# A change to a kernel

A Trainium2 kernel in Tile. Each change is traced through the code before it is run; then its result is given, and at the end why.

## The inputs

From the reference program:

~~~python
D_MODEL = 1024
BATCH = 1
SEQ = 1024
DEPTH = 1
DEC_BATCH = 8
DEC_SEQ = 4
PAST_LEN = 8192
PAGE_SIZE = 128
EPS = 1e-6
A_HEADS = D_MODEL // 256
A_DK = 128
A_DV = 128
A_QK_W = A_HEADS * A_DK
A_V_W = A_HEADS * A_DV
A_CONV = 4
A_CONV_CH = 2 * A_QK_W + A_V_W
A_CHUNK = 64
A_IN = A_CONV_CH + A_V_W + 2 * A_HEADS
B_N = 64
B_HEADS = D_MODEL // 128
B_W = B_HEADS * B_N
B_DECAY_LORA = 64
B_AAA_LORA = 64
B_GATE_LORA = 128
B_LN_EPS = 64e-5
B_IN = 3 * B_W + B_DECAY_LORA + B_AAA_LORA + B_GATE_LORA
C_WIDTH = D_MODEL // 2
C_BLOCKS = 8
C_BLOCK = C_WIDTH // C_BLOCKS
C_CONV = 4
C_POW = 8.0
C_IN = 2 * C_WIDTH
N_BRANCH = 3
BRANCH_W = A_V_W
G_IN = N_BRANCH * D_MODEL
N_IN = A_IN + B_IN + C_IN + G_IN
D_FF = 4 * D_MODEL
kernel_name = 'hybrid_gdn_rwkv7_rglru_decode_step'
_first_inputs = setup_inputs
_narrow_inputs = setup_inputs
~~~

The reference program's inputs, by name, type and shape:

~~~text
x_prompt: float32 [1, 1024, 1024]
x_sample: float32 [8, 4, 1024]
state_a_S: float32 [1, 8, 4, 128, 128]
state_a_conv: float32 [1, 8, 3, 1536]
state_b_S: float32 [1, 8, 8, 64, 64]
state_b_shift: float32 [1, 8, 1, 1792]
state_c_h: float32 [1, 8, 512]
state_c_conv: float32 [1, 8, 3, 512]
norm1_g: float32 [1, 1024]
w_in: float32 [1, 1024, 7944]
a_conv_w: float32 [1, 4, 1536]
a_A_log: float32 [1, 4]
a_dt_bias: float32 [1, 4]
a_norm_g: float32 [1, 128]
b_mu: float32 [1, 1792]
b_w0: float32 [1, 512]
b_w_up: float32 [1, 64, 512]
b_a0: float32 [1, 512]
b_a_up: float32 [1, 64, 512]
b_g_up: float32 [1, 128, 512]
b_k_k: float32 [1, 512]
b_k_a: float32 [1, 512]
b_r_k: float32 [1, 8, 64]
b_ln_w: float32 [1, 512]
b_ln_b: float32 [1, 512]
c_conv_w: float32 [1, 4, 512]
c_conv_b: float32 [1, 512]
c_wa: float32 [1, 8, 64, 64]
c_ba: float32 [1, 512]
c_wx: float32 [1, 8, 64, 64]
c_bx: float32 [1, 512]
c_L: float32 [1, 512]
w_branch: float32 [1, 3, 512, 1024]
w_out: float32 [1, 1024, 1024]
norm2_g: float32 [1, 1024]
w_up: float32 [1, 1024, 4096]
w_down: float32 [1, 4096, 1024]
final_norm_g: float32 [1024]
~~~

## The kernel

This version passes the check below. Parts that the changes do not touch are left out, as marked.

~~~python
from contextlib import ExitStack
import numpy as np
import concourse.bass as bass
import concourse.tile as tile
from concourse import mybir
F32 = mybir.dt.float32
F32R = mybir.dt.float32r
I32 = mybir.dt.int32
AXX = mybir.AxisListType.X
AF = mybir.ActivationFunctionType
ALU = mybir.AluOpType
PSUM = bass.MemoryType.PSUM
D = 1024
T0 = 1024
NB = 8
NS = 4
TS = NB * NS
# ... lines 18 to 21 left out
SEG = 256
EPS = 1e-6
GN_EPS = 64e-5
DECAY_C = float(np.exp(-0.5))
# ... lines 26 to 67 left out
NP_ = _pcols()
# ... lines 69 to 73 left out
def _consts():
# ... lines 75 to 91 left out
    lo = (q[:, None] // 16 % 2 == 1) & (c32[None, :] // 16 == 0)
# ... lines 93 to 130 left out
def pack(i):
# ... lines 132 to 143 left out
    P = np.zeros((128, NP_), np.float32)
# ... lines 145 to 172 left out
    lo = np.zeros((128, 3, 512), np.float32)
# ... lines 174 to 201 left out
def unpack(r):
    y = r["yT"].transpose(2, 1, 0).reshape(NT, D)
    ac = r["o_ac"].transpose(2, 1, 0).reshape(27, 1536)
    bs = r["o_bs"].transpose(2, 1, 0).reshape(9, 1792)
    ch = r["o_ch"].transpose(2, 1, 0).reshape(9, 512)
# ... lines 207 to 216 left out
class K:
# ... lines 218 to 220 left out
        self.V, self.A, self.P, self.T, self.S = (tc.nc.vector, tc.nc.scalar, tc.nc.gpsimd, tc.nc.tensor, tc.nc.sync)
        self.n = 0
        self.lo_eng = tc.nc.vector
    def pool(self, name, bufs=1, side=None, psum=False):
# ... lines 225 to 230 left out
    def tile(self, pool, shape, tag, bufs=None, dt=F32):
        self.n += 1
        kw = {} if bufs is None else {"bufs": bufs}
        return pool.tile(list(shape), dt, name=f"{tag}_{self.n}", tag=tag, **kw)
    def c(self, name, rows=128):
        if name in self.fill:
            return self.fill[name][:rows]
        o, n = CCOL[name]
        return self.con[:rows, o:o + n]
    def p(self, name, k=0):
        o, _ = PCOL[name]
        return self.par[:, o + k:o + k + 1]
    def d(self, name, k=0):
        t = self.der[name]
        return t[:, k:k + 1]
    def weights(self, src):
        his, los = [], []
        for q in range(2):
# ... lines 249 to 251 left out
            lo = self.tile(self.wp, [128, 4, 128], "wlo", self.wb[1], F32R)
# ... lines 253 to 259 left out
    def mm3(self, ps, whi, wlo, xhi, xlo, ks, start, stop):
        T = self.T
# ... lines 262 to 267 left out
    def gemm(self, src, xhi, xlo, evac, order=((0, 0), (1, 0), (0, 1), (1, 1), (2, 0), (2, 1))):
        hi, lo = self.weights(src)
# ... lines 270 to 278 left out
    def gemm_half(self, src, xhi, xlo, evac, groups=range(NG)):
        hi, lo = self.weights(src)
# ... lines 281 to 289 left out
    def padded(self, name, hist, state, tag, bufs, gemm=None):
# ... lines 291 to 309 left out
def build(tc, ap):
    nc = tc.nc
    with ExitStack() as ctx:
        k = K(tc, ctx, ap)
        V, A, P, T, S = k.V, k.A, k.P, k.T, k.S
# ... lines 315 to 318 left out
        k.pr = pr_cm.__enter__()
# ... lines 320 to 325 left out
        k.par = cp.tile([128, NP_], F32, name="par")
# ... lines 327 to 332 left out
        scr = {}
        scr["y"] = tc.dram_tile([3, 4, 128, NT], F32, name="scr_y")
        scr["t"] = tc.dram_tile([3, 8, 128, NT], F32, name="scr_t")
        zwb, zwa = 1 + T0 + NB * 5, 3 + T0 + NB * 7
        scr["l"] = tc.dram_tile([128, 2, NT], F32, name="scr_l")
        scr["zb"] = [tc.dram_tile([128, 3, zwb], F32, name=f"scr_zb{s}") for s in range(4)]
# ... lines 339 to 355 left out
        with k.pool("n1", side="right") as np_:
# ... lines 357 to 375 left out
                        (V if e == "V" else P).tensor_tensor(out=sq, in0=xg[:, j], in1=xg[:, j], op=ALU.mult)
# ... lines 377 to 410 left out
            def start_gemm(g):
                for i, nm in enumerate(START):
                    ps = k.gps()
                    hi, lo = wts[nm]
# ... lines 415 to 428 left out
        def par(name):
            o, n = PCOL[name]
            return k.par[:, o:o + n]
        V.tensor_scalar(out=der("omu", 14), in0=par("bmu"), scalar1=-1.0, scalar2=1.0, op0=ALU.mult, op1=ALU.add)
        V.tensor_scalar(out=der("hw0", 4), in0=par("bw0"), scalar1=0.5, scalar2=None, op0=ALU.mult)
        V.tensor_scalar(out=der("ha0", 4), in0=par("ba0"), scalar1=0.5, scalar2=None, op0=ALU.mult)
        V.tensor_scalar(out=der("hang", 1), in0=par("ang"), scalar1=0.5, scalar2=None, op0=ALU.mult)
        V.tensor_scalar(out=der("oka", 4), in0=par("bka"), scalar1=-1.0, scalar2=1.0, op0=ALU.mult, op1=ALU.add)
        V.tensor_scalar(out=der("hba", 4), in0=par("cba"), scalar1=0.5, scalar2=None, op0=ALU.mult)
        V.tensor_scalar(out=der("hbx", 4), in0=par("cbx"), scalar1=0.5, scalar2=None, op0=ALU.mult)
        t1, t2 = der("t1", 4), der("t2", 4)
        A.activation(out=t1, in_=par("cL"), func=AF.Abs)
        A.activation(out=t1, in_=t1, func=AF.Exp, scale=-1.0)
        A.activation(out=t1, in_=t1, func=AF.Ln, bias=k.c("one"))
        V.tensor_scalar(out=t2, in0=par("cL"), scalar1=-1.0, scalar2=0.0, op0=ALU.mult, op1=ALU.max)
        V.tensor_tensor(out=t1, in0=t1, in1=t2, op=ALU.add)
        V.tensor_scalar(out=der("cs", 4), in0=t1, scalar1=-4.0, scalar2=None, op0=ALU.mult)
        V.tensor_scalar(out=der("ncs", 4), in0=t1, scalar1=4.0, scalar2=None, op0=ALU.mult)
        A.activation(out=der("nea", 1), in_=par("alog"), func=AF.Exp)
        V.tensor_scalar(out=k.der["nea"], in0=k.der["nea"], scalar1=-1.0, scalar2=None, op0=ALU.mult)
        mp_cm = k.pool("bc", side="right")
        mp = mp_cm.__enter__()
        ps_cm = k.pool("pseq", psum=True)
        pq = ps_cm.__enter__()
        def big(n=NT):
            return k.tile(mp, [128, n], "a4", 6)
        def rps(fam="r"):
            return k.tile(k.pr, [128, 512], "r" + fam, 2)
        def k1(shape=(128, SEG), tag="k1", bufs=6):
            return k.tile(mp, shape, tag, bufs)
# ... lines 459 to 473 left out
        SEGS = [(SEG * i, SEG) for i in range(T0 // SEG)] + [(T0, TS)]
        def window(w, seg, hist):
            t0, n = seg
            if t0 == T0:
                sv = w[:, :NB * (hist + NS)].rearrange("p (b w) -> p b w", b=NB)
                return lambda j: sv[:, :, j:j + NS]
            return lambda j: w[:, j:j + n]
# ... lines 481 to 490 left out
        A.activation(out=t, in_=ya, func=AF.Abs)
        A.activation(out=t, in_=t, func=AF.Exp, scale=-1.0)
        A.activation(out=t, in_=t, func=AF.Ln, bias=k.c("one"))
        V.scalar_tensor_tensor(out=t, in0=ya, scalar=0.0, in1=t, op0=ALU.max, op1=ALU.add)
        V.tensor_scalar(out=t, in0=t, scalar1=k.d("nea"), scalar2=None, op0=ALU.mult)
        V.tensor_tensor_scan(out=glt, data0=m128, data1=t, initial=0.0, op0=ALU.mult, op1=ALU.add)
# ... lines 497 to 499 left out
        for b0, nb in ((0, 4), (4, 4), (8, 1)):
# ... lines 501 to 508 left out
        ps = k.tile(k.pr, [128, 4, 128], "rr", 2)
# ... lines 510 to 514 left out
        V.tensor_tensor(out=glm, in0=k.c("gls", 32).rearrange("p (b h) -> p b h", b=8),
                        in1=gla[:32, 8:9].to_broadcast([32, 8, 4]), op=ALU.mult)
# ... lines 517 to 519 left out
        A.activation(out=glb.rearrange("p b h -> p (b h)"), in_=ps[:, 2, 0:32], func=AF.Exp)
        sc = c2.tile([128, 7, 9, 4], F32, name="sc")
        tg = c2.tile([128, 9, 4], F32, name="tg")
        for r, bs in ((128, slice(0, 8)), (32, slice(8, 9))):
# ... lines 524 to 533 left out
        A.activation(out=egl, in_=gla[:, 0:8], func=AF.Exp)
        def shift(wf, ci, seg, dst, tmpt):
            A.activation(out=as_(tmpt, seg), in_=wf(0), func=AF.Copy, scale=k.p("bmu", ci))
            V.scalar_tensor_tensor(out=as_(dst, seg), in0=wf(1), scalar=k.d("omu", ci), in1=as_(tmpt, seg),
                                   op0=ALU.mult, op1=ALU.add)
        def bchunk(name, ci):
            z, sv = zst[name] if name in zst else k.padded(name, 1, st_bs[:, ci], "z", 2)
            P.tensor_copy(o_bs[:, ci, 0:1], z[:, T0:T0 + 1])
            P.tensor_copy(o_bs[:, ci, 1:], sv[:, :, NS])
            return z
        FULL = ((0, T0), (T0, TS))
        def lora_in(name, ci):
            z = bchunk(name, ci)
            dst, t_ = big(), big()
# ... lines 548 to 551 left out
        A.activation(out=lg, in_=lg, func=AF.Tanh, scale=0.5)
        V.tensor_scalar(out=lg, in0=lg, scalar1=0.5, scalar2=0.5, op0=ALU.mult, op1=ALU.add)
        S.dma_start(scr["l"][:, 1], lg)
        lw = lora_in("xwa", 12)
        A.activation(out=lw[0:64], in_=lw[0:64], func=AF.Tanh)
        S.dma_start(scr["l"][:, 0], lw)
        sp_cm.__exit__(None, None, None)
        cw = k.tile(mp, [128, 2, 4, 128], "GM", 1)
        S.dma_start(cw, ap["cw"])
        def c_in(i):
# ... lines 562 to 564 left out
            for seg in FULL:
                wf = window(z[:, wcols(seg, 3)], seg, 3)
# ... lines 567 to 603 left out
        cur = c_in(0)
        for i in range(4):
            nxt = c_in(i + 1) if i < 3 else None
            c_scan(i, *cur)
            cur = nxt
        mp_cm.__exit__(None, None, None)
        mp_cm = k.pool("mid", side="right")
        mp = mp_cm.__enter__()
# ... lines 612 to 635 left out
        Q = [slice(32 * i, 32 * i + 32) for i in range(4)]
        def expand(out, x, mask, nb, q):
            V.tensor_tensor(out=out.rearrange("p b (q c) -> p b q c", q=q), in0=x.unsqueeze(2).to_broadcast([128, nb, q, x.shape[2]]),
                            in1=mask.unsqueeze(1).unsqueeze(3).to_broadcast([128, nb, q, x.shape[2]]), op=ALU.mult)
        def tri32(fam, nb, l_of, transposed, u16):
            tl = lambda nm: k.tile(mp, [128, 4 if fam == "r" else 2, 32], nm + fam, 1)[:, :nb]
            w = lambda a: a.rearrange("p b c -> p (b c)")
            XT, X = tl("ixt"), tl("ix")
            expand(XT, u16, k.c("h2"), nb, 2)
            V.transpose(out=w(X), in_=w(XT))
            ps = rps(fam)
            psv = ps[:, :nb * 32].rearrange("p (b c) -> p b c", b=nb)
            for b in range(nb):
                for i in range(4):
                    T.matmul(psv[Q[i], b], l_of(i, b), (X if transposed else XT)[Q[i], b], start=True, stop=True)
            y = tl("iy")
            V.tensor_tensor(out=y, in0=psv, in1=k.c("lo16" if transposed else "nup16").unsqueeze(1).to_broadcast([128, nb, 32]), op=ALU.mult)
            ps = rps(fam)
            psv = ps[:, :nb * 32].rearrange("p (b c) -> p b c", b=nb)
            for b in range(nb):
                for i in range(4):
                    if transposed:
                        T.matmul(psv[Q[i], b], y[Q[i], b], XT[Q[i], b], start=True, stop=True)
                    else:
                        T.matmul(psv[Q[i], b], X[Q[i], b], y[Q[i], b], start=True, stop=True)
            V.tensor_tensor(out=XT, in0=psv, in1=XT, op=ALU.add)
# ... lines 662 to 720 stand in the diff
                        T.matmul(ps[H[h], b:b + 1], tt[H[h], 64 * b:64 * b + 64], k.c("ones")[H[h], 0:1], start=True, stop=True)
                rk2 = k.tile(mp, [128, 4], "rk2", 2)
# ... lines 723 to 755 stand in the diff
                    psv = ps[:, :nb * 128].rearrange("p (b c) -> p b c", b=nb)
                    for b in range(nb):
                        T.matmul(psv[:, b], BK[H[h], b].rearrange("p j t -> p (j t)"), AR[H[h], b].rearrange("p j t -> p (j t)"),
                                 start=True, stop=True)
                    V.tensor_tensor(out=GM[:, h, 0:nb], in0=psv,
                                    in1=k.c("gms" if samp else "gm").unsqueeze(1).to_broadcast([128, nb, 128]), op=ALU.mult)
                BT = k1([128, 4, 128], "BT", 2)
                ps = rps()
                for b in range(nb):
                    T.transpose(ps[:, 128 * b:128 * b + 128], BK[:, b].rearrange("p j t -> p (j t)"), k.c("ident"))
                A.copy(BT[:, 0:nb], ps[:, :nb * 128].rearrange("p (b c) -> p b c", b=nb))
                M = k.tile(mp, [128, 4, 64], "im", 2)[:, :nb]
                for h in range(2):
                    V.tensor_tensor(out=M[H[h]], in0=GM[H[h], h, 0:nb, 0:64],
# ... lines 770 to 775 stand in the diff
                    expand(W, u16, k.c("d4"), nb, 4)
                else:
                    X, XT, y = tri32("r", nb, lambda i, b: M[Q[i], b, 32 * (i % 2):32 * (i % 2) + 32], True, u16)
                    expand(W, XT, k.c("d2"), nb, 2)
                    ps = rps()
                    psv = ps[:, :nb * 32].rearrange("p (b c) -> p b c", b=nb)
# ... lines 782 to 796 stand in the diff
                    for h in range(2):
                        T.matmul(psv[H[h], b], GM[H[1 - h], h, b, 0:64], UV[H[1 - h], b, h], start=True, stop=True)
                VT = k1([128, 4, 64], "VT", 2)
# ... lines 800 to 868 stand in the diff
                mv = k.tile(mp, [128, 2, 4], "mv", 2)[:, :, :nb]
                V.tensor_reduce(out=mv[:, 0], in_=O, axis=AXX, op=ALU.add)
                V.tensor_scalar(out=mv[:, 0], in0=mv[:, 0], scalar1=1.0 / 64, scalar2=None, op0=ALU.mult)
                V.tensor_tensor(out=O, in0=O, in1=mv[:, 0].unsqueeze(2).to_broadcast([128, nb, 64]), op=ALU.subtract)
                A.square(sq, O)
                V.tensor_reduce(out=mv[:, 1], in_=sq, axis=AXX, op=ALU.add)
                V.tensor_scalar(out=mv[:, 1], in0=mv[:, 1], scalar1=1.0 / 64, scalar2=GN_EPS, op0=ALU.mult, op1=ALU.add)
                rs = rsqrt(mv[:, 1], [128, nb], "r")
                V.tensor_tensor(out=O, in0=O, in1=rs.unsqueeze(2).to_broadcast([128, nb, 64]), op=ALU.mult)
                ps = k.tile(pq, [128, 512], "sr", 1)
                for b in range(nb):
# ... lines 880 to 889 stand in the diff
                if ci is not None:
                    store_tail(o_ac[:, ci], z, sv, 3)
                S.dma_start(scr["za"][h][:, j], z[:, 0:zwa])
            return dict(h=h, St=None)
        def gdn_seg(R, seg):
            h = R["h"]
            if True:
                t0, n0 = seg
                samp = t0 == T0
                nb = 1 if samp else SEG // 128
                n = 32 if samp else 128
                zw = k.tile(mp, [128, 4, SEG + 3], "zwa", 1)
                wc_ = wcols(seg, 3)
                nw = wc_.stop - wc_.start
                S.dma_start(zw[:, :, :nw], scr["za"][h][:, :, wc_])
                gr = k.tile(mp, [128, SEG], "gr", 1)
                S.dma_start(gr[:, :n0], scr["g"][h:h + 1, t0:t0 + n0].to_broadcast([128, n0]))
                kq = k.tile(mp, [128, 2, SEG], "kq", 2)
                vv = k.tile(mp, [128, SEG], "vv", 1)
                zg = k.tile(mp, [128, SEG], "zg", 2)
                for j, ci in enumerate((4 + h, h, 8 + h)):
                    wf = window(zw[:, j, :nw], seg, 3)
                    a3 = as_(kq[:, j] if j < 2 else vv, seg)
                    A.activation(out=a3, in_=wf(0), func=AF.Copy, scale=k.p("acw", ci))
                    for w_ in range(1, 4):
                        V.scalar_tensor_tensor(out=a3, in0=wf(w_), scalar=k.p("acw", 12 * w_ + ci), in1=a3, op0=ALU.mult, op1=ALU.add)
                    if j == 1:
                        E = k.tile(mp, [128, 2, SEG], "E", 1)
                        A.activation(out=E[:, :, :n0], in_=kq[:, :, :n0], func=AF.Tanh, scale=0.5)
                        V.scalar_tensor_tensor(out=kq[:, :, :n0], in0=E[:, :, :n0], scalar=1.0, in1=kq[:, :, :n0],
                                               op0=ALU.add, op1=ALU.mult)
                zf = window(zw[:, 3, :nw], seg, 3)(3)
# ... lines 922 to 927 left out
                kv = k.tile(mp, [128, 2, 2, 128], "kv", 2)
# ... lines 929 to 944 left out
                bs = slice(t0 // 128, t0 // 128 + nb)
# ... lines 946 to 949 left out
                for b in range(nb):
                    blk = t0 // 128 + b
                    lk = slice(128 * b, 128 * b + n)
                    tk = slice(t0 + 128 * b, t0 + 128 * b + n)
# ... lines 954 to 956 left out
                    ar = k.tile(mp, [128, 2, 128], "ar", 2)
# ... lines 958 to 960 left out
                    A.activation(out=ar[:n, 0, :n], in_=ar[:n, 0, :n], func=AF.Exp, bias=sc[:n, 4, blk, h:h + 1])
                    A.activation(out=ar[:n, 1, :n], in_=ar[:n, 1, :n], func=AF.Exp, bias=sc[:n, 5, blk, h:h + 1])
# ... lines 963 to 965 left out
                if samp:
# ... lines 967 to 970 left out
                St = R["St"]
                TT = k.tile(mp, [128, 2, 128], "TT", 2)
                if samp:
                    V.tensor_tensor(out=TT[:32, 0, 0:32].rearrange("p (q c) -> p q c", q=2),
                                    in0=u16[:, 0].unsqueeze(1).to_broadcast([32, 2, 16]),
                                    in1=k.c("d4", 32)[:, 0:2].unsqueeze(2).to_broadcast([32, 2, 16]), op=ALU.mult)
                else:
                    X, XT, y = tri32("g", nb, lambda i, b: LA[Q[i], b, 0, 32 * i:32 * i + 32], False, u16)
                    expand(TT, XT, k.c("q4"), nb, 4)
                    X64 = k.tile(mp, [64, 2, 64], "x64", 1)
                    V.tensor_tensor(out=X64.rearrange("p b (q c) -> p b q c", q=2), in0=X[0:64].unsqueeze(2).to_broadcast([64, nb, 2, 32]),
                                    in1=k.c("d2", 64).unsqueeze(1).unsqueeze(3).to_broadcast([64, nb, 2, 32]), op=ALU.mult)
                    ps = rps("g")
                    psv = ps[:, :nb * 32].rearrange("p (b c) -> p b c", b=nb)
                    for b in range(nb):
                        for a in (0, 2):
                            T.matmul(psv[Q[a], b], LA[Q[a + 1], b, 0, 32 * a:32 * a + 32], XT[Q[a + 1], b], start=True, stop=True)
                    A.mul(y[Q[0]], psv[Q[0]], -1.0)
                    A.mul(y[Q[2]], psv[Q[2]], -1.0)
                    ps = rps("g")
                    psv = ps[:, :nb * 32].rearrange("p (b c) -> p b c", b=nb)
                    for b in range(nb):
# ... lines 993 to 1001 stand in the diff
                    y64 = k.tile(mp, [64, 2, 64], "y64", 1)
                    A.mul(y64, ps[0:64, 0:64 * nb].rearrange("p (b c) -> p b c", b=nb), -1.0)
                    ps = rps("g")
                    for b in range(nb):
                        T.matmul(ps[0:64, 64 * b:64 * b + 64], X64[:, b], y64[:, b], start=True, stop=True)
                    A.copy(TT[0:64, 0:nb, 64:128], ps[0:64, 0:64 * nb].rearrange("p (b c) -> p b c", b=nb))
                oa = k.tile(mp, [128, 2, 128], "oa", 1)
                oss = k.tile(mp, [128, 2], "oss", 2)
                if samp:
                    S0s = k.tile(mp, [128, NB, 128], "S0", 1)
                    S.dma_start(S0s, ap["st_aS"][h])
                for b in range(nb):
                    blk = t0 // 128 + b
                    lk = slice(128 * b, 128 * b + n)
                    if not samp:
                        p1 = k.tile(pq, [128, 512], "sg", 1)
                    first = blk == 0
                    tm = k.tile(mp, [128, 128], "gtm", 1)
                    qs = k.tile(mp, [128, 128], "gqs", 1)
                    if samp:
                        pz = k.tile(pq, [128, 512], "sg", 1)
                        pzv = pz[:, 0:64].rearrange("p (j b t) -> p j b t", j=2, b=NB)
                        for bb in range(NB):
                            T.matmul(pzv[:, :, bb], S0s[:, bb], kq[:, :, 4 * bb:4 * bb + 4], start=True, stop=True)
                        zT = k.tile(mp, [128, 2, 32], "gzT", 1)
                        V.tensor_copy(zT.rearrange("p j t -> p (j t)"), pz[:, 0:64])
                        p1 = k.tile(pq, [128, 512], "sg", 1)
                        for j in range(2):
                            T.transpose(p1[:32, 128 * j:128 * j + 128], zT[:, j], k.c("ident"))
                    elif not first:
                        for j in range(2):
                            T.matmul(p1[:, 128 * j:128 * j + 128], kq[:, j, lk], St, start=True, stop=True)
                    if first:
                        tmv = kv[:, 1, b]
                    else:
                        V.scalar_tensor_tensor(out=tm[:n], in0=p1[:n, 0:128], scalar=sl[:, 1, b:b + 1], in1=kv[:n, 1, b],
                                               op0=ALU.mult, op1=ALU.add)
                        A.activation(out=qs[:n], in_=p1[:n, 128:256], func=AF.Copy, scale=sc[:n, 0, blk, h:h + 1])
                        tmv = tm[:n]
# ... lines 1041 to 1046 stand in the diff
                    else:
                        V.tensor_tensor(out=oa[:n, b], in0=p1[:n, 384:512], in1=qs[:n], op=ALU.add)
                    osq = k.tile(mp, [128, 128], "jk", 1)
                    A.activation(out=osq[:n], in_=oa[:n, b], func=AF.Square, accum_out=oss[:n, b:b + 1])
                    if samp:
                        P.tensor_tensor(out=S0s, in0=S0s, in1=glb[:, :, h:h + 1].to_broadcast([128, NB, 128]), op=ALU.mult)
                        for q in range(2):
                            ux = k.tile(mp, [128, 4, 128], "ux", 1)[:32]
                            P.tensor_tensor(out=ux, in0=u[:32].unsqueeze(1).to_broadcast([32, 4, 128]),
                                            in1=k.c("ubm", 32)[:, 4 * q:4 * q + 4].unsqueeze(2).to_broadcast([32, 4, 128]), op=ALU.mult)
                            p2 = k.tile(pq, [128, 512], "sg", 1)
                            T.matmul(p2, kv[:32, 0, b], ux.rearrange("p b c -> p (b c)"), start=True, stop=True)
                            sf = S0s[:, 4 * q:4 * q + 4].rearrange("p b c -> p (b c)")
                            V.tensor_tensor(out=sf, in0=p2, in1=sf, op=ALU.add)
# ... lines 1061 to 1067 stand in the diff
                        else:
                            V.scalar_tensor_tensor(out=Sn, in0=St, scalar=egl[:, blk, h:h + 1], in1=p2[:, 0:128], op0=ALU.mult, op1=ALU.add)
                        St = Sn
                        if blk == 7:
                            S.dma_start(ap["o_aS"][h], St)
                R["St"] = St
                yield
                V.tensor_scalar(out=oss[:n, :nb], in0=oss[:n, :nb], scalar1=1.0 / 128, scalar2=None, op0=ALU.mult)
                V.scalar_tensor_tensor(out=oss[:n, :nb], in0=ss[:, 1], scalar=128.0 * EPS, in1=oss[:n, :nb], op0=ALU.mult, op1=ALU.add)
                rs = rsqrt(oss[:n, :nb], [n, nb], "o")
                ps = k.tile(pq, [128, 512], "sg", 1)
                for b in range(nb):
                    A.activation(out=oa[:n, b], in_=oa[:n, b], func=AF.Copy, scale=rs[:, b:b + 1])
                    T.transpose(ps[:, 128 * b:128 * b + n], oa[:n, b], k.c("ident", n)[:, :n])
# ... lines 1082 to 1097 stand in the diff
        mp_cm.__exit__(None, None, None)
        mg_cm = k.pool("mrg", side="left")
        mg = mg_cm.__enter__()
        yp_cm = k.pool("yp", side="left")
        yp = yp_cm.__enter__()
        def load_y(n):
            hi, lo = [], []
            for j in range(4):
                yr = k.tile(yp, [128, NT], "yr", 1)
                S.dma_start(yr, scr["y"][n, j])
# ... lines 1108 to 1111 left out
                A.copy(a, yr)
                V.tensor_tensor(out=b, in0=yr, in1=a.bitcast(F32), op=ALU.subtract)
                hi.append(a)
                lo.append(b)
            return hi, lo
        yc = load_y(2)
        def gate(n, c):
            tz = k.tile(k.zp, [128, NT], "z", 2)
            def evg(g, ps):
                A.activation(out=tz[:, gl(g)], in_=ps, func=AF.Tanh, scale=0.5)
            k.gemm_in(f"g{n}_{c}", evg)
            S.dma_start(scr["t"][n, c], tz)
# ... lines 1124 to 1259 left out
~~~

## The check

Each version is built for the chip and then run in the instruction-level simulator with its race detector on. The run must end, and the outputs must be finite and agree with the reference within bounds. A version can fail by a data race, a semaphore race, a deadlock, NaN or inf, wrong values, a read of memory that it has not written, or a refusal by the build. The simulator fills memory that was never written with NaN and refuses most reads of bytes that still belong to an earlier tile. Tile gives a tile its slot at its first write; tiles of one tag take their slots in the order in which the code first writes them, while other ready work may be reordered; a deadlock over slots is found when the kernel is built.

## Change 1, to the kernel above

~~~diff
--- before.py
+++ after.py
@@ -662,59 +662,79 @@
             V.transpose(out=w(X), in_=w(XT))
             return X, XT, tl("iz")
         H = [slice(0, 64), slice(64, 128)]
-        def rwkv_gemm(s):
-            for j, (nm, ci) in enumerate((("br", s), ("bk", 4 + s), ("bv", 8 + s))):
-                z = bchunk(f"{nm}{s}", ci)
-                S.dma_start(scr["zb"][s][:, j], z[:, 0:zwb])
-            lo = k.tile(mp, [128, 3, 128], "lora", 1)
-            S.dma_start(lo, ap["lora"][s])
-            return dict(s=s, lora=lo, N=None)
+        def rwkv_gemm(s2):
+            lo = k.tile(mp, [128, 2, 3, 128], "lora", 1)
+            for i in range(2):
+                s = 2 * s2 + i
+                for j, (nm, ci) in enumerate((("br", s), ("bk", 4 + s), ("bv", 8 + s))):
+                    z = bchunk(f"{nm}{s}", ci)
+                    S.dma_start(scr["zb"][s][:, j], z[:, 0:zwb])
+                S.dma_start(lo[:, i], ap["lora"][s])
+            return dict(s2=s2, lora=lo, N=None)
         def rwkv_seg(R, seg):
-            s, lora = R["s"], R["lora"]
+            s2, lora = R["s2"], R["lora"]
             if True:
                 t0, n = seg
                 samp = t0 == T0
-                nb, tl = (1, 32) if samp else (SEG // 64, 64)
+                nb, tl, w = (2, 32, 64) if samp else (4, 64, 128)
                 tk = slice(t0, t0 + n)
-                f = lambda a: a[:, :n]
-                ch = lambda a: a[:, :n].rearrange("p (c t) -> p c t", t=tl)
-                zw = k.tile(mp, [128, 3, SEG + 1], "zwb", 1)
+                pr = lambda a, i: a[:, w * i:w * i + n]
+                ch = lambda a: a[:, :nb * 64].rearrange("p (c t) -> p c t", t=64)[:, :, 0:tl]
+                ii = lambda a: a[:, :2 * w].rearrange("p (i t) -> p i t", i=2)[:, :, 0:n]
+                pad = lambda a: P.memset(a[:, :nb * 64].rearrange("p (c t) -> p c t", t=64)[:, :, 32:64], 0.0)
+                pc = lambda nm: par(nm)[:, 2 * s2:2 * s2 + 2].unsqueeze(2).to_broadcast([128, 2, n])
+                zw = k.tile(mp, [128, 2, 3, SEG // 2 + 1], "zwb", 1)
                 wc_ = wcols(seg, 1)
                 nw = wc_.stop - wc_.start
-                S.dma_start(zw[:, :, :nw], scr["zb"][s][:, :, wc_])
-                wf = [window(zw[:, j, :nw], seg, 1) for j in range(3)]
-                ll = k.tile(mp, [128, 2, SEG], "ll", 1)
+                for i in range(2):
+                    S.dma_start(zw[:, i, :, :nw], scr["zb"][2 * s2 + i][:, :, wc_])
+                ll = k.tile(mp, [128, 2, SEG // 2], "ll", 2)
                 S.dma_start(ll[:, :, :n], scr["l"][:, :, tk])
+                def shifted(j, dst, tmp):
+                    for i in range(2):
+                        shift(window(zw[:, i, j, :nw], seg, 1), 4 * j + 2 * s2 + i, seg, pr(dst, i), pr(tmp, i))
                 AR = k1([128, 4, 2, 64], "AR", 2)
                 BK = k1([128, 4, 2, 64], "BK", 1)
                 if samp:
                     for a in (AR, BK):
-                        P.memset(a[:, 0, :, 32:64], 0.0)
+                        P.memset(a[:, 0:nb, :, 32:64], 0.0)
                 ar = lambda j: AR[:, 0:nb, j, 0:tl]
                 ps = rps()
-                T.matmul(ps[:, 0:n], lora[:, 0], ll[:, 0, :n], start=True, stop=True)
-                T.matmul(ps[:, 256:256 + n], lora[:, 1], ll[:, 0, :n], start=True, stop=True)
                 WA = k1([128, 2, SEG], "WA", 1)
-                A.activation(out=WA[:, 0, :n], in_=ps[:, 0:n], func=AF.Tanh, scale=0.5, bias=k.d("hw0", s))
-                A.activation(out=WA[:, 1, :n], in_=ps[:, 256:256 + n], func=AF.Tanh, scale=0.5, bias=k.d("ha0", s))
-                A.activation(out=WA[:, :, :n], in_=WA[:, :, :n], func=AF.Copy, scale=0.5, bias=0.5)
+                for j, bias in ((0, "hw0"), (1, "ha0")):
+                    for i in range(2):
+                        T.matmul(pr(ps[:, 256 * j:256 * j + 256], i), lora[:, i, j], ll[:, 0, :n], start=True, stop=True)
+                    for i in range(2):
+                        A.activation(out=pr(WA[:, j], i), in_=pr(ps[:, 256 * j:256 * j + 256], i), func=AF.Tanh, scale=0.5,
+                                     bias=k.d(bias, 2 * s2 + i))
                 lgd, av = WA[:, 0], WA[:, 1]
+                if samp:
+                    for a in (lgd, av):
+                        A.activation(out=ch(a), in_=ch(a), func=AF.Copy, scale=0.5, bias=0.5)
+                else:
+                    A.activation(out=WA, in_=WA, func=AF.Copy, scale=0.5, bias=0.5)
                 G = k1()
-                V.tensor_tensor_scan(out=f(G), data0=k.c("m4" if samp else "m64"), data1=f(lgd), initial=0.0,
-                                     op0=ALU.mult, op1=ALU.add)
-                V.tensor_tensor(out=f(lgd), in0=f(G), in1=f(lgd), op=ALU.subtract)
-                A.activation(out=f(lgd), in_=f(lgd), func=AF.Exp, scale=-DECAY_C)
+                if samp:
+                    for i in range(2):
+                        V.tensor_tensor_scan(out=pr(G, i), data0=k.c("m4"), data1=pr(lgd, i), initial=0.0, op0=ALU.mult, op1=ALU.add)
+                else:
+                    V.tensor_tensor_scan(out=G, data0=k.c("m64"), data1=lgd, initial=0.0, op0=ALU.mult, op1=ALU.add)
+                V.tensor_tensor(out=ch(lgd), in0=ch(G), in1=ch(lgd), op=ALU.subtract)
+                A.activation(out=ch(lgd), in_=ch(lgd), func=AF.Exp, scale=-DECAY_C)
                 ei, eg = k1(), G
-                A.activation(out=f(ei), in_=f(G), func=AF.Exp, scale=DECAY_C)
-                A.activation(out=f(eg), in_=f(G), func=AF.Exp, scale=-DECAY_C)
-                wc = k.tile(mp, [128, 8], "wc", 2)
-                P.tensor_copy(wc[:, 0:NB if samp else nb], eg[:, 3:32:4] if samp else eg[:, 63::64])
+                A.activation(out=ch(ei), in_=ch(G), func=AF.Exp, scale=DECAY_C)
+                A.activation(out=ch(eg), in_=ch(G), func=AF.Exp, scale=-DECAY_C)
+                wc = k.tile(mp, [128, 16], "wc", 2)
+                if samp:
+                    P.tensor_copy(wc.rearrange("p (i b) -> p i b", i=2), ch(eg)[:, :, 3:32:4])
+                else:
+                    P.tensor_copy(wc[:, 0:nb], eg[:, 63::64])
                 zk, kk, tt = k1(), k1(), k1()
-                shift(wf[1], 4 + s, seg, zk, tt)
-                A.activation(out=f(kk), in_=f(zk), func=AF.Copy, scale=k.p("bkk", s))
+                shifted(1, zk, tt)
+                V.tensor_tensor(out=ii(kk), in0=ii(zk), in1=pc("bkk"), op=ALU.mult)
                 if samp:
-                    P.memset(tt[:, 32:64], 0.0)
-                A.square(f(tt), f(kk))
+                    pad(tt)
+                A.square(ch(tt), ch(kk))
                 ps = rps()
                 for b in range(nb):
                     for h in range(2):
@@ -723,33 +743,19 @@
                 V.tensor_scalar(out=rk2[:, :nb], in0=ps[:, 0:nb], scalar1=EPS, scalar2=None, op0=ALU.add)
                 V.reciprocal(out=rk2[:, :nb], in_=rk2[:, :nb])
                 V.scalar_tensor_tensor(out=ar(0), in0=ch(kk), scalar=-1.0, in1=ch(lgd), op0=ALU.mult, op1=ALU.mult)
-                V.tensor_tensor(out=f(kk), in0=f(kk), in1=f(av), op=ALU.mult)
-                A.activation(out=f(av), in_=f(av), func=AF.Identity, scale=k.p("bka", s), bias=k.d("oka", s))
-                V.tensor_tensor(out=f(zk), in0=f(zk), in1=f(av), op=ALU.mult)
+                V.tensor_tensor(out=ch(kk), in0=ch(kk), in1=ch(av), op=ALU.mult)
+                for i in range(2):
+                    A.activation(out=pr(av, i), in_=pr(av, i), func=AF.Identity, scale=k.p("bka", 2 * s2 + i), bias=k.d("oka", 2 * s2 + i))
+                V.tensor_tensor(out=ch(zk), in0=ch(zk), in1=ch(av), op=ALU.mult)
                 for src, j in ((kk, 0), (zk, 1)):
                     for h in range(2):
                         V.tensor_tensor(out=BK[H[h], 0:nb, j if h == 0 else 1 - j, 0:tl], in0=ch(src)[H[h]], in1=ch(ei)[H[h]], op=ALU.mult)
-                zr, zv = k1(), k1(tag="zv", bufs=2)
-                shift(wf[0], s, seg, zr, tt)
+                zr, zv = k1(tag="zr", bufs=2), k1(tag="zv", bufs=2)
+                shifted(0, zr, tt)
                 V.tensor_tensor(out=ar(1), in0=ch(zr), in1=ch(eg), op=ALU.mult)
-                V.scalar_tensor_tensor(out=f(zr), in0=f(zr), scalar=k.p("brk", s), in1=f(zk), op0=ALU.mult, op1=ALU.mult)
-                shift(wf[2], 8 + s, seg, zv, tt)
-                UV = k1([128, 4, 2, 64], "UV", 2)
-                if samp:
-                    P.memset(zv[:, 32:64], 0.0)
-                ps = rps()
-                for b in range(nb):
-                    for h in range(2):
-                        T.matmul(ps[H[1 - h], 64 * b:64 * b + 64], zv[H[h], 64 * b:64 * b + 64], k.c("eye64")[H[h]], start=True, stop=True)
-                pv4 = ps[:, :nb * 64].rearrange("p (b c) -> p b c", b=nb)
-                A.copy(UV[64:128, 0:nb, 0], pv4[64:128])
-                A.copy(UV[0:64, 0:nb, 1], pv4[0:64])
-                ps = rps()
-                T.matmul(ps[:, 0:n], k.c("bones"), f(zr), start=True, stop=True)
-                T.matmul(ps[:, 256:256 + n], lora[:, 2], ll[:, 1, :n], start=True, stop=True)
-                V.tensor_tensor(out=f(zv), in0=ps[:, 0:n], in1=f(zv), op=ALU.mult)
-                og = k1(tag="og", bufs=2)
-                A.copy(f(og), ps[:, 256:256 + n])
+                V.tensor_tensor(out=ii(zr), in0=ii(zr), in1=pc("brk"), op=ALU.mult)
+                V.tensor_tensor(out=ch(zr), in0=ch(zr), in1=ch(zk), op=ALU.mult)
+                shifted(2, zv, tt)
                 GM = k.tile(mp, [128, 2, 4, 128], "GM", 2)
                 for h in range(2):
                     ps = rps()
@@ -770,6 +776,27 @@
                                     in1=rk2[H[h], :nb].unsqueeze(2).to_broadcast([64, nb, 64]), op=ALU.mult)
                 u16 = inv16("r", M.rearrange("p b (q c) -> p b q c", q=4), k.c("d4"), nb, 128, False)
                 yield
+                UV = k1([128, 4, 2, 64], "UV", 1)
+                if samp:
+                    pad(zv)
+                ps = rps()
+                for b in range(nb):
+                    for h in range(2):
+                        T.matmul(ps[H[1 - h], 64 * b:64 * b + 64], zv[H[h], 64 * b:64 * b + 64], k.c("eye64")[H[h]], start=True, stop=True)
+                pv4 = ps[:, :nb * 64].rearrange("p (b c) -> p b c", b=nb)
+                A.copy(UV[64:128, 0:nb, 0], pv4[64:128])
+                A.copy(UV[0:64, 0:nb, 1], pv4[0:64])
+                ps = rps()
+                if samp:
+                    for i in range(2):
+                        T.matmul(pr(ps, i), k.c("bones"), pr(zr, i), start=True, stop=True)
+                else:
+                    T.matmul(ps[:, 0:256], k.c("bones"), zr, start=True, stop=True)
+                for i in range(2):
+                    T.matmul(pr(ps[:, 256:512], i), lora[:, i, 2], ll[:, 1, :n], start=True, stop=True)
+                V.tensor_tensor(out=ch(zv), in0=ch(ps), in1=ch(zv), op=ALU.mult)
+                og = k1(tag="og", bufs=2)
+                A.copy(ch(og), ch(ps[:, 256:512]))
                 W = k.tile(mp, [128, 4, 64], "invr", 2)[:, :nb]
                 N = R["N"]
                 if samp:
@@ -782,15 +809,15 @@
                     for b in range(nb):
                         for a in (0, 2):
                             T.matmul(psv[Q[a + 1], b], M[Q[a], b, 32:64], X[Q[a], b], start=True, stop=True)
-                    A.copy(y[Q[1]], psv[Q[1]])
-                    A.copy(y[Q[3]], psv[Q[3]])
+                    V.tensor_copy(y[Q[1]], psv[Q[1]])
+                    V.tensor_copy(y[Q[3]], psv[Q[3]])
                     ps = rps()
                     psv = ps[:, :nb * 32].rearrange("p (b c) -> p b c", b=nb)
                     for b in range(nb):
                         for a in (0, 2):
                             T.matmul(psv[Q[a], b], y[Q[a + 1], b], XT[Q[a + 1], b], start=True, stop=True)
-                    A.copy(W[Q[0], :, 32:64], psv[Q[0]])
-                    A.copy(W[Q[2], :, 32:64], psv[Q[2]])
+                    V.tensor_copy(W[Q[0], :, 32:64], psv[Q[0]])
+                    V.tensor_copy(W[Q[2], :, 32:64], psv[Q[2]])
                 ps = rps()
                 psv = ps[:, :nb * 64].rearrange("p (b c) -> p b c", b=nb)
                 for b in range(nb):
@@ -800,69 +827,75 @@
                 A.copy(VT[:, 0:nb], psv)
                 O = k1([128, 4, 64], "k3", 2)[:, :nb]
                 if samp:
-                    N0s = k.tile(mp, [128, NB, 64], "S0", 1)
-                    S.dma_start(N0s, ap["st_bS"][s])
-                    zT = k.tile(mp, [128, 2, 64], "zT", 1)
+                    N0s = k.tile(mp, [128, 2, NB, 64], "S0", 1)
+                    zT = k.tile(mp, [128, 2, 2, 64], "zT", 1)
                     P.memset(zT, 0.0)
                     pz = k.tile(pq, [128, 512], "sr", 1)
-                    pzv = pz[:, 0:64].rearrange("p (j b t) -> p j b t", j=2, b=NB)
-                    for bb in range(NB):
-                        for h in range(2):
-                            T.matmul(pzv[H[h], :, bb], N0s[H[h], bb], AR[H[h], 0, :, 4 * bb:4 * bb + 4], start=True, stop=True)
-                    V.tensor_copy(zT[:, :, 0:32], pz[:, 0:64].rearrange("p (j t) -> p j t", j=2))
-                for b in range(nb):
+                    for i in range(2):
+                        S.dma_start(N0s[:, i], ap["st_bS"][2 * s2 + i])
+                        pzv = pz[:, 64 * i:64 * i + 64].rearrange("p (j b t) -> p j b t", j=2, b=NB)
+                        for bb in range(NB):
+                            for h in range(2):
+                                T.matmul(pzv[H[h], :, bb], N0s[H[h], i, bb], AR[H[h], i, :, 4 * bb:4 * bb + 4], start=True, stop=True)
+                    V.tensor_copy(zT[:, :, :, 0:32], pz[:, 0:128].rearrange("p (i j t) -> p i j t", i=2, j=2))
+                first = N is None and not samp
+                for b in range(nb // 2):
+                    c = lambda i: (nb // 2) * i + b
+                    bs = slice(b, nb, nb // 2)
                     p1 = k.tile(pq, [128, 512], "sr", 1)
-                    first = N is None and not samp
+                    v1 = lambda q: p1[:, 128 * q:128 * q + 128].rearrange("p (i c) -> p i c", i=2)
+                    ih = [(i, H[h], h) for i in range(2) for h in range(2)]
                     if first:
-                        tm = VT[:, b]
+                        tm = VT[:, bs]
                     else:
-                        tm = k.tile(mp, [128, 64], "tm", 2)
-                        for h in range(2):
-                            r = H[h]
+                        tm = k.tile(mp, [128, 2, 64], "tm", 2)
+                        for i, r, h in ih:
                             if samp:
-                                T.matmul(p1[r, 0:64], zT[r, 0], k.c("eye64")[r], start=True, stop=True)
+                                T.matmul(v1(0)[r, i], zT[r, i, 0], k.c("eye64")[r], start=True, stop=True)
                             else:
-                                T.matmul(p1[r, 0:64], AR[r, b, 0], N[r], start=True, stop=True)
-                        V.tensor_tensor(out=tm, in0=p1[:, 0:64], in1=VT[:, b], op=ALU.add)
-                    for h in range(2):
-                        T.matmul(p1[H[h], 64:128], W[H[h], b], tm[H[h]], start=True, stop=True)
-                    V.tensor_scalar(out=UV[0:64, b, 0], in0=p1[0:64, 64:128], scalar1=rk2[0:64, b:b + 1], scalar2=None, op0=ALU.mult)
-                    A.activation(out=UV[64:128, b, 1], in_=p1[64:128, 64:128], func=AF.Copy, scale=rk2[64:128, b:b + 1])
-                    for h in range(2):
-                        r = H[h]
+                                T.matmul(v1(0)[r, i], AR[r, c(i), 0], N[r, i], start=True, stop=True)
+                        V.tensor_tensor(out=tm, in0=v1(0), in1=VT[:, bs], op=ALU.add)
+                    for i, r, h in ih:
+                        T.matmul(v1(1)[r, i], W[r, c(i)], tm[r, i], start=True, stop=True)
+                    V.tensor_tensor(out=UV[0:64, bs, 0], in0=v1(1)[0:64], in1=rk2[0:64, bs].unsqueeze(2).to_broadcast([64, 2, 64]), op=ALU.mult)
+                    V.tensor_tensor(out=UV[64:128, bs, 1], in0=v1(1)[64:128], in1=rk2[64:128, bs].unsqueeze(2).to_broadcast([64, 2, 64]), op=ALU.mult)
+                    if not samp:
+                        for i, r, h in ih:
+                            T.matmul(v1(2)[r, i], BT[:, c(i), 64 * h:64 * h + 64], UV[:, c(i), h], start=True, stop=True)
+                    for i, r, h in ih:
                         if samp:
-                            T.matmul(p1[r, 192:256], zT[r, 1], k.c("eye64")[r], start=True, stop=False)
+                            T.matmul(v1(3)[r, i], zT[r, i, 1], k.c("eye64")[r], start=True, stop=False)
                         elif not first:
-                            T.matmul(p1[r, 192:256], AR[r, b, 1], N[r], start=True, stop=False)
-                        T.matmul(p1[r, 192:256], GM[:, h, b, 64:128], UV[:, b, h], start=first, stop=True)
-                    A.copy(O[:, b], p1[:, 192:256])
+                            T.matmul(v1(3)[r, i], AR[r, c(i), 1], N[r, i], start=True, stop=False)
+                        T.matmul(v1(3)[r, i], GM[:, h, c(i), 64:128], UV[:, c(i), h], start=first, stop=True)
+                    A.copy(O[:, bs], v1(3))
                     if samp:
-                        p2 = k.tile(pq, [128, 512], "sr", 1)
-                        for q in range(2):
-                            ux = k.tile(mp, [128, 2, 4, 64], "ux", 1)
-                            for h in range(2):
-                                P.tensor_tensor(out=ux[:, h], in0=UV[:, b, h].unsqueeze(1).to_broadcast([128, 4, 64]),
-                                                in1=k.c("uvm")[:, 4 * q:4 * q + 4].unsqueeze(2).to_broadcast([128, 4, 64]), op=ALU.mult)
-                            for h in range(2):
-                                T.matmul(p2[H[h], 256 * q:256 * q + 256], BT[:, b, 64 * h:64 * h + 64],
-                                         ux[:, h].rearrange("p b c -> p (b c)"), start=True, stop=True)
-                        nf = N0s.rearrange("p b c -> p (b c)")
-                        V.tensor_tensor(out=nf, in0=p2, in1=nf, op=ALU.add)
-                        P.tensor_tensor(out=N0s, in0=N0s, in1=wc[:, 0:NB].unsqueeze(2).to_broadcast([128, NB, 64]), op=ALU.mult)
-                        S.dma_start(ap["o_bSs"][s], N0s)
+                        for i in range(2):
+                            p2 = k.tile(pq, [128, 512], "sr", 1)
+                            for q in range(2):
+                                ux = k.tile(mp, [128, 2, 4, 64], "ux", 1)
+                                for h in range(2):
+                                    P.tensor_tensor(out=ux[:, h], in0=UV[:, i, h].unsqueeze(1).to_broadcast([128, 4, 64]),
+                                                    in1=k.c("uvm")[:, 4 * q:4 * q + 4].unsqueeze(2).to_broadcast([128, 4, 64]), op=ALU.mult)
+                                for h in range(2):
+                                    T.matmul(p2[H[h], 256 * q:256 * q + 256], BT[:, i, 64 * h:64 * h + 64],
+                                             ux[:, h].rearrange("p b c -> p (b c)"), start=True, stop=True)
+                            nf = N0s[:, i].rearrange("p b c -> p (b c)")
+                            V.tensor_tensor(out=nf, in0=p2, in1=nf, op=ALU.add)
+                            P.tensor_tensor(out=N0s[:, i], in0=N0s[:, i], in1=wc[:, 8 * i:8 * i + 8].unsqueeze(2).to_broadcast([128, NB, 64]), op=ALU.mult)
+                            S.dma_start(ap["o_bSs"][2 * s2 + i], N0s[:, i])
                     else:
-                        for h in range(2):
-                            T.matmul(p1[H[h], 128:192], BT[:, b, 64 * h:64 * h + 64], UV[:, b, h], start=True, stop=True)
-                        Nn = k.tile(mp, [128, 64], "N", 2)
+                        Nn = k.tile(mp, [128, 2, 64], "N", 2)
+                        wcb = wc[:, bs].unsqueeze(2).to_broadcast([128, 2, 64])
                         if first:
-                            V.tensor_scalar(out=Nn, in0=p1[:, 128:192], scalar1=wc[:, b:b + 1], scalar2=None, op0=ALU.mult)
+                            V.tensor_tensor(out=Nn, in0=v1(2), in1=wcb, op=ALU.mult)
                         else:
-                            Nw = k.tile(mp, [128, 64], "Nw", 2)
-                            A.activation(out=Nw, in_=N, func=AF.Copy, scale=wc[:, b:b + 1])
-                            V.scalar_tensor_tensor(out=Nn, in0=p1[:, 128:192], scalar=wc[:, b:b + 1], in1=Nw, op0=ALU.mult, op1=ALU.add)
-                        N = Nn
+                            V.tensor_tensor(out=Nn, in0=v1(2), in1=N, op=ALU.add)
+                            V.tensor_tensor(out=Nn, in0=Nn, in1=wcb, op=ALU.mult)
+                        N, first = Nn, False
                         if t0 + 64 * b == T0 - 64:
-                            S.dma_start(ap["o_bS"][s], N)
+                            for i in range(2):
+                                S.dma_start(ap["o_bS"][2 * s2 + i], N[:, i])
                 R["N"] = N
                 yield
                 sq = k1([128, 4, 64], "k3", 2)[:, :nb]
@@ -880,10 +913,12 @@
                     for h in range(2):
                         T.matmul(ps[H[h], 64 * b:64 * b + 64], O[H[h], b], k.c("eye64")[H[h]], start=True, stop=True)
                 O = k1(tag="k3", bufs=2)
-                A.activation(out=f(O), in_=ps[:, 0:n], func=AF.Identity, scale=k.p("lnw", s), bias=k.p("lnb", s))
-                P.tensor_tensor(out=f(O), in0=f(O), in1=f(zv), op=ALU.add)
-                P.tensor_tensor(out=f(O), in0=f(O), in1=f(og), op=ALU.mult)
-                S.dma_start(scr["y"][1, s][:, tk], f(O))
+                for i in range(2):
+                    A.activation(out=pr(O, i), in_=pr(ps, i), func=AF.Identity, scale=k.p("lnw", 2 * s2 + i), bias=k.p("lnb", 2 * s2 + i))
+                P.tensor_tensor(out=ch(O), in0=ch(O), in1=ch(zv), op=ALU.add)
+                P.tensor_tensor(out=ch(O), in0=ch(O), in1=ch(og), op=ALU.mult)
+                for i in range(2):
+                    S.dma_start(scr["y"][1, 2 * s2 + i][:, tk], pr(O, i))
         def gdn_gemm(h):
             for j, (nm, ci) in enumerate((("ak", 4 + h), ("aq", h), ("av", 8 + h), ("az", None))):
                 z, sv = k.padded(f"{nm}{h}", 3, None if ci is None else st_ac[:, ci], "z", 2)
@@ -993,9 +1028,9 @@
                         for a in (0, 2):
                             T.matmul(psv[Q[a], b], X[Q[a], b], y[Q[a], b], start=True, stop=True)
                         T.matmul(psv[Q[1], b], y[Q[0], b], X[Q[0], b], start=True, stop=True)
-                    A.copy(TT[Q[2], 0:nb, 96:128], psv[Q[2]])
-                    A.copy(X64[Q[1], :, 0:32], psv[Q[1]])
-                    A.copy(TT[Q[0], 0:nb, 32:64], psv[Q[0]])
+                    V.tensor_copy(TT[Q[2], 0:nb, 96:128], psv[Q[2]])
+                    V.tensor_copy(X64[Q[1], :, 0:32], psv[Q[1]])
+                    V.tensor_copy(TT[Q[0], 0:nb, 32:64], psv[Q[0]])
                     ps = rps("g")
                     for b in range(nb):
                         T.matmul(ps[0:64, 64 * b:64 * b + 64], LA[64:128, b, 0, 0:64], TT[64:128, b, 64:128], start=True, stop=True)
@@ -1041,6 +1076,8 @@
                     T.matmul(p1[:n, 256:384], TT[:n, b, :n], tmv, start=True, stop=True)
                     u = k.tile(mp, [128, 128], "gu", 2)
                     A.copy(u[:n], p1[:n, 256:384])
+                    if not samp:
+                        T.matmul(p1[:, 0:128], kv[:, 0, b], u, start=True, stop=True)
                     T.matmul(p1[:n, 384:512], LA[:n, b, 1, :n], u[:n], start=True, stop=True)
                     if first:
                         V.tensor_copy(oa[:n, b], p1[:n, 384:512])
@@ -1061,7 +1098,6 @@
                         S.dma_start(ap["o_aSs"][h], S0s)
                     else:
                         p2 = p1
-                        T.matmul(p2[:, 0:128], kv[:, 0, b], u, start=True, stop=True)
                         Sn = k.tile(mp, [128, 128], "St", 2)
                         if first:
                             V.tensor_copy(Sn, p2[:, 0:128])
@@ -1082,16 +1118,22 @@
                 V.scalar_tensor_tensor(out=zg[:, :n0], in0=ps[:, :n0], scalar=k.d("hang"), in1=zg[:, :n0], op0=ALU.mult, op1=ALU.mult)
                 S.dma_start(scr["y"][0, h][:, t0:t0 + n0], zg[:, :n0])
         table("exp_and_others")
+        SEGB = [(SEG // 2 * i, SEG // 2) for i in range(2 * T0 // SEG)] + [(T0, TS)]
         cur = [iter((0, 0)), iter((0, 0))]
-        for s in range(4):
-            Rb, Ra = rwkv_gemm(s), gdn_gemm(s)
-            for seg in SEGS:
-                nxt = [rwkv_seg(Rb, seg), gdn_seg(Ra, seg)]
-                for u, v in zip(cur[::-1], nxt[::-1]):
-                    next(v)
-                    next(u)
-                    next(u, None)
-                cur = nxt
+        def step(q, unit):
+            next(unit, None)
+            next(cur[q], None)
+            next(cur[q], None)
+            cur[q] = unit
+        ra = rb = None
+        for i in range(20):
+            if i % 5 == 0:
+                ra = gdn_gemm(i // 5)
+            if i in (0, 10):
+                rb = rwkv_gemm(i // 10)
+            step(0, gdn_seg(ra, SEGS[i % 5]))
+            if i % 10 < 9:
+                step(1, rwkv_seg(rb, SEGB[i % 10]))
         for u in cur:
             next(u)
             next(u, None)
~~~

### Trace

1. Hunks in diff order.
   - `rwkv_gemm(s2)`: covers two head pairs; one "lora" tile [128,2,3,128], tag bufs 1.
   - `rwkv_seg`, phase 1: 128 tokens of two pairs side by side; new helpers `pr`, `ch`, `ii`, `pad`, `pc`; tags "zwb" 1, "ll" 2, "wc" [128,16], "zr" 2.
   - The UV, bonus and `og` block moves from before the first `yield` to after it; "UV" goes from 2 to 1.
   - Four evacuations in the inverse go from A to V.
   - Recurrence: both pairs per trip, bank tag "sr"; "tm", "N", "zT" and "S0" reshaped, "Nw" gone.
   - Tail: normalisation and stores per pair.
   - `gdn_seg`: three evacuations go to V; the `kv` by `u` matmul moves earlier.
   - Driver: `SEGB`, `step`, a loop of 20.

2. Shapes. In prefill `nb, tl, w` = 4, 64, 128 and n = 128, so `pr(a,1)` is columns 128:256, and `ch` gives chunks 0,1 for pair 0 and 2,3 for pair 1. `c = lambda i: (nb // 2) * i + b` gives 0 and 2 at b=0, 1 and 3 at b=1; `bs = slice(b, nb, nb // 2)` names the same chunks. In the sample segment nb=2, w=64, n=32: `pr(a,1)` is 64:96, `ch` takes 0:32 of each 64, and `bs` is 0:2:2, which names only chunk 0?

3. Correction to that last slice: `nb // 2` is 1, so `slice(0, 2, 1)` names chunks 0 and 1. The indices agree. `zw` rows of 129 hold 128+1 prefill columns and NB*5 = 40 sample columns.

4. Is padding of the sample chunks ever read unwritten? `ch` reads skip columns 32:64. The ones-matmul reads `tt` 64 wide after `pad(tt)`. The transposing matmul reads `zv` after `pad(zv)`. AR and BK are memset for `0:nb`. `ch(ps)` reads 0:32 and 64:96, just what `pr(ps, i)` wrote. `wc` sample: `ch(eg)[:, :, 3:32:4]` has 2 by 8 elements and fills 16 columns. This closes.

5. Operands. `pc` uses `par(nm)`, defined above as `k.par[:, o:o + n]`, so two columns broadcast to [128,2,n]. Every new V instruction has at most one PSUM input: `v1(0)` with VT, `v1(1)` with rk2, `v1(2)` with N or wcb. The Trainium skill allows a VectorE instruction one PSUM tensor input; the rule is kept. The P instructions touch only SBUF tiles.

6. Accumulation in the "sr" bank. Can another start clear an open group? The last loop issues `stop=False` for v1(3) and at once the GM matmul into the same place, per (i, h); no other start falls between. The v1(2) groups are single matmuls issued before. The skill says a start clears bits, not data, so finished results stay. This closes.

7. State maths. Old: Nn = p1*wc + N*wc. New: (v1(2)+N)*wc. Same value. With `first` set False after b=0, b=1 reads N. The store fires at t0=896, b=1 (896+64 = 960 = T0-64). This closes.

8. gdn. The moved matmul writes `p1[:, 0:128]` after `tm` has read `p1[:n, 0:128]`; Tile orders that write after the read. In the first block there is no earlier reader. `u` is written just above it. The Sn readers come later. This closes.

9. Driver. SEGB has 8+1 = 9 entries; `i % 10 < 9` steps rwkv at i = 0..8 and 10..18. `step` runs phase 1 of the new unit, then phases 2 and 3 of the old one. At i=8 the sample unit of s2=0 runs phase 1 only. At i=9 rwkv is not stepped. At i=10 `rwkv_gemm(1)` is traced, then phase 1 of the new unit, and only then phases 2 and 3 of that old sample unit. The final loop drains both queues.

10. Which tiles span the delay? Phase 1 to 2 or 3 readers: AR, GM, BT, zr, zv, ll, wc, rk2, M, u16. Those visible have bufs 2, and two units are alive at most. BK (1) ends in phase 1; UV (1) starts and ends in phase 2. "k1" with 6: G, ei, zk, kk, tt and `m` in `inv16`, six per unit, all ended in phase 1. The remaining one is "lora", `k.tile(mp, [128, 2, 3, 128], "lora", 1)`, one slot.

11. Who still reads the old lora after the new one is first written? The moved block holds `T.matmul(pr(ps[:, 256:512], i), lora[:, i, 2], ll[:, 1, :n], start=True, stop=True)`, now after the first `yield`, so in phase 2. In the earlier version every lora read stood before that `yield`, so the old tile was finished when the next `rwkv_gemm` was traced.

12. At i=10 the new tile's first write is `S.dma_start(lo[:, i], ap["lora"][s])`. With one slot it waits for release of lora(s2=0), which needs all its accessors, including the phase 2 matmul of the sample unit. Could that matmul simply be scheduled ahead? It writes `ps = rps()`, tag "rr", 2 slots, and tiles of one tag are first written in code order.

13. In code order, after `rwkv_gemm(1)`, the new unit's phase 1 takes its first `rps()` tile, whose first write is `T.matmul(pr(ps[:, 256 * j:256 * j + 256], i), lora[:, i, j], ll[:, 0, :n], ...)` with the new lora. The old sample unit's phase 2 "rr" tiles, among them the zv transpose and the one holding the lora matmul, come after it.

14. So the ring: new lora DMA waits for the old lora's release; the release waits for the old unit's matmul into a later "rr" tile; that tile's first write waits for the new unit's first "rr" tile; that one waits for the new lora DMA. No free second "rr" slot helps, since the order of first writes holds the later tile back. No engine choice or timing enters. The ring closes once, at i=10.

15. Does anything soften it? "lora" is passed bufs 1 explicitly, so the pool default does not apply. Both units use family "r" through `rps()`, and `k.tile(k.pr, [128, 512], "r" + fam, 2)` gives the one tag. For i = 0..8 a single lora tile serves, so there is no earlier ring there.

16. Space: zr adds 2048 bytes, lora 1536, zT 512; UV gives back 2048. The growth is small and the total cannot be formed from the printed lines.

17. Weighing: indices, padding, PSUM groups and maths hold. The single-slot lora read after the `yield` makes a slot cycle on every schedule, found while the kernel is built and before any value is computed. Forecast: a deadlock at the change from s2=0 to s2=1.

Verdict before the run: it deadlocks (chance of passing: 5 in 100).

### Result

The version deadlocked.

~~~text
DeadlockException: Deadlock detected!
Tile zT_2542_14554 (needed by I-14555, InstMemset from kernel.py::832) is waiting for a slot of tag 'zT' of pool 'mid' (bufs=1); all of that tag's slots are held by zT_1535_9293.
Tile lora_1394_8353 (needed by I-8648, InstDMACopy from kernel.py::672) is waiting for a slot of tag 'lora' of pool 'mid' (bufs=1); all of that tag's slots are held by lora_276_2063.
Tile zwb_1606_9648 (needed by I-9649, InstDMACopy from kernel.py::690) is waiting for a slot of tag 'zwb' of pool 'mid' (bufs=1); all of that tag's slots are held by zwb_1498_9130.
Tile ll_1607_9651 (needed by I-9652, InstDMACopy from kernel.py::692) is waiting for a slot of tag 'll' of pool 'mid' (bufs=2); all of that tag's slots are held by ll_1247_7419, ll_1499_9133.
Tile i16ur_1742_10305 (needed by I-10306, InstTensorCopy from kernel.py::629) is waiting for a slot of tag 'i16ur' of pool 'mid' (bufs=2); all of that tag's slots are held by i16ur_1524_9232, i16ur_1632_9750.
Tile S0_2059_12165 (needed by I-12166, InstDMACopy from kernel.py::1047) is waiting for a slot of tag 'S0' of pool 'mid' (bufs=1); all of that tag's slots are held by S0_1534_9292.
Tile zwa_2241_13113 (needed by I-13114, InstDMACopy from kernel.py::939) is waiting for a slot of tag 'zwa' of pool 'mid' (bufs=1); all of that tag's slots are held by zwa_2130_12551.
Tile kq_2132_12555 (needed by I-12558, InstActivation from kernel.py::948) is waiting for a slot of tag 'kq' of pool 'mid' (bufs=2); all of that tag's slots are held by kq_1885_11101, kq_2033_12041.
Tile gr_2353_13681 (needed by I-13682, InstDMACopy from kernel.py::941) is waiting for a slot of tag 'gr' of pool 'mid' (bufs=1); all of that tag's slots are held by gr_2242_13115.
Tile ar_2257_13179 (needed by I-13180, InstTensorTensor from kernel.py::994) is waiting for a slot of tag 'ar' of pool 'mid' (bufs=2); all of that tag's slots are held by ar_2146_12617, ar_2148_12626.
[cut]
~~~

## Trying a fix

Steps 11 to 14 found this ring: lora_1394_8353 (I-8648, kernel.py::672, bufs=1) waits for lora_276_2063. The other waits shown, among them zT_2542_14554, likely follow; the list is cut. Reading the gate matmul before the yield frees lora without a second slot.

~~~diff
--- before.py
+++ after.py
@@ -757,4 +757,9 @@
                 V.tensor_tensor(out=ch(zr), in0=ch(zr), in1=ch(zk), op=ALU.mult)
                 shifted(2, zv, tt)
+                ps = rps()
+                for i in range(2):
+                    T.matmul(pr(ps, i), lora[:, i, 2], ll[:, 1, :n], start=True, stop=True)
+                og = k1(tag="og", bufs=2)
+                A.copy(ch(og), ch(ps))
                 GM = k.tile(mp, [128, 2, 4, 128], "GM", 2)
                 for h in range(2):
@@ -793,9 +798,5 @@
                 else:
                     T.matmul(ps[:, 0:256], k.c("bones"), zr, start=True, stop=True)
-                for i in range(2):
-                    T.matmul(pr(ps[:, 256:512], i), lora[:, i, 2], ll[:, 1, :n], start=True, stop=True)
                 V.tensor_tensor(out=ch(zv), in0=ch(ps), in1=ch(zv), op=ALU.mult)
-                og = k1(tag="og", bufs=2)
-                A.copy(ch(og), ch(ps[:, 256:512]))
                 W = k.tile(mp, [128, 4, 64], "invr", 2)[:, :nb]
                 N = R["N"]
~~~

All reads of lora now stand before the yield, so its one slot is free for the next DMA before any tile of the old unit's second phase. The tile og now lives from phase 1 to phase 3, but two units are alive at most and it has two slots. No SBUF slot is added. What remains is a fault hidden so far: the space total, or a value in a line left out. That seems less likely than a pass. Chance of passing: 80 in 100.

The patched version passed the check.

The run bears out that with every read of lora before the `yield` the single slot suffices, and that the build, the values and the SBUF space hold; the patched version was not run on a chip. The patch cures the fault. It gives up part of the change: the gate matmul and the `og` copy return to phase 1, and `og` lives longer. A second "lora" slot, 3072 bytes, would by the same reasoning also open the ring; it was not run, and the printed lines do not show whether its space is there.

## Why change 1 failed

The deciding rule is the stated order of first writes within a tag, joined with a slot count of 1 in the code. A single slot is safe across units only if all readers of the old tile can finish without anything that waits for the new tile.

The kernel before the change also had one "lora" slot; there every read stood before the `yield`, so nothing traced after the next `rwkv_gemm` still needed the old tile.

The "rr" link stays likely, since no printed line of the message names it.

On a chip. The build stops while the instructions are being ordered, so no program exists and nothing reaches a chip.

The trace in hindsight. Step 2 gives the sample slice as 0:2:2, and step 3 corrects it to `slice(0, 2, 1)`. Steps 9 and 11 to 14 decided the case and hold, with the "rr" link of step 13 an inference that no printed line of the message names. Recounted and holding: 2048, 1536 and 512 bytes added against 2048 given back, and the store at 896 + 64 = 960. Step 16 leaves out "tm" and "N", which add 512 bytes each, "wc", which adds 64, and "Nw", which gives back 512. It left the space total open; the patched version, with the same tile sizes and slot counts, passed, so the space suffices. No second fault showed.

To carry over. When work moves behind a `yield` in a pipelined generator, list every tile it reads with its slot count. Check whether a first write that needs one of those slots is now traced before the moved read, and whether the read must wait behind that write, for example through the order of another tag.
